# A change to a kernel

A Trainium2 kernel in raw Bass. Each change is traced through the code before it is run; then its result is given, and at the end why.

## The inputs

From the reference program:

~~~python
D_MODEL = 1024
BATCH = 1
SEQ = 256
DEPTH = 2
CTX_LEN = 256
GRID_W = 64
N_HEADS = 16
HEAD_DIM = D_MODEL // N_HEADS
D_FF = 2816
N_MIXERS = 2
NA_KH_MAX = 8
NA_KW = 16
NA_QC = 16
NA_KBW = 2 * NA_KW
CONV_W = 3
ROPE_BASE = 10000.0
N_MOD = 9
N_NA_LAYERS = (DEPTH + N_MIXERS - 1) // N_MIXERS
N_CONV_LAYERS = DEPTH // N_MIXERS
DN_ALPHA = (2.0 * DEPTH) ** 0.25
DN_BETA = (8.0 * DEPTH) ** -0.25
LN_EPS = 1e-6
N_META = 16
CHUNK = 128
PAD = CHUNK
ROPE_THETA = 10000.0
EPS = 1e-6
LB_FLOOR = 1e-30
RET_HEADS = 4
RET_DK = 128
RET_DV = 256
HG_HEADS = 8
HG_DK = 128
HG_DV = 128
DA_HEADS = 8
DA_DH = 64
DA_DV = 2 * DA_DH
N_BRANCH = 3
BRANCH_WIDTH = 1024
Q_BLOCK = 128
MASK_VALUE = -1e30
RET_QK_W = RET_HEADS * RET_DK
RET_V_W = RET_HEADS * RET_DV
HG_K_W = HG_HEADS * HG_DK
HG_V_W = HG_HEADS * HG_DV
DA_QK_W = DA_HEADS * 2 * DA_DH
DA_V_W = DA_HEADS * DA_DV
IN_WIDTH = sum(IN_SPLITS)
F32 = jnp.float32
_drawn_inputs = setup_inputs
def setup_inputs(seed=0):
    out = dict(first_inputs(seed))
    for name, value in second_inputs(seed + 1).items():
        if name != "x":
            out[name + "_2"] = value
    return out
def setup_inputs(seed=0):
    import zlib
    import numpy as np
    out = dict(_drawn_inputs(seed))
    spreads = {}
    factors = {'na_rpb': 26.951,
     'hg_lb_2': 13.119,
     'da_subln_g_2': 4.827,
     'norm_ffn_g_2': 2.842,
     'ffn_conv_b_2': 5.51,
     'norm_final_g_2': 8.114}
    for name, (base, spread) in spreads.items():
        noise = np.random.default_rng([zlib.crc32(name.encode()), seed]).standard_normal(out[name].shape)
        drawn = base * np.exp(spread * noise) if base else spread * noise
        out[name] = jnp.asarray(drawn.astype(out[name].dtype))
    for name, factor in factors.items():
        out[name] = (out[name] * factor).astype(out[name].dtype)
    return out
~~~

## The kernel

This version passes the check below. Parts that the changes do not touch are left out, as marked.

~~~python
from contextlib import ExitStack
import math
import numpy as np
import concourse.bass as bass
from concourse import mybir
F32 = mybir.dt.float32
F32R = mybir.dt.float32r
I32 = mybir.dt.int32
ALU = mybir.AluOpType
ACT = mybir.ActivationFunctionType
AX = mybir.AxisListType
P = 128
# ... lines 13 to 16 left out
SEQ = 256
CTX = 256
N_META = 16
T1 = SEQ + CTX
T2 = N_META + SEQ
# ... lines 22 to 28 left out
ADA_FIRST = 4
# ... lines 30 to 39 left out
TURN = 4
# ... lines 41 to 84 left out
def second_constants():
# ... lines 86 to 99 left out
    reset = np.ones(T2, np.float32)
# ... lines 101 to 110 left out
def gemm_steps(w):
    steps = []
    def add(name, units, src, layer=0, t0=0, T=SEQ, kch=SHALLOW, unroll=False):
# ... lines 114 to 121 left out
    def paired(ap, first, second):
        v = ap.rearrange("(k p) n -> p k n", p=P)
        def src(u, k0, nk):
            return [(v[:, k0:k0 + nk, bass.ds(at + P * u, P)], slice(0, nk), slice(x * P, (x + 1) * P))
                    for x, at in enumerate((first, second))]
        return src
    for layer in range(DEPTH):
        for r in range(3):
            T = T1 if (layer, r) == (0, 0) else SEQ
# ... lines 131 to 135 left out
            elif layer == 0:
                add("q", 4, plain(w["na_w_qkv"][0], 0), layer)
                add("k", 4, plain(w["na_w_qkv"][0], D), layer, T=T1)
                add("v", 4, plain(w["na_w_qkv"][0], 2 * D), layer, T=T1)
# ... lines 140 to 146 left out
            steps[-1]["norm"] = True
    for layer in range(DEPTH):
        w_in = w["w_in_2"][layer]
        for n, kinds in enumerate(((("store", 8, 0, 0), ("gate", 4, 2048, 16)),
# ... lines 151 to 153 left out
            for kind, units, at, tile in kinds:
                add(kind, units, plain(w_in, at), layer, T=T2)
                steps[-1]["tile"] = tile
                steps[-1]["after_rms"] = at == 0
# ... lines 158 to 162 left out
        steps[-1]["rms"] = ("ffn_g", layer)
# ... lines 164 to 166 left out
        steps[-1]["rms"] = ("mix_g", layer + 1) if layer + 1 < DEPTH else ("final_g", 0)
    U, S = 0, 0
    for s in steps:
        s["U0"], s["S0"] = U, S
        U += s["units"]
        S += s["units"] * len(s["kch"])
    return steps, S
def part_hosts():
    return [S0 + x * n // parts for S0, n, parts in ADA_HOSTS for x in range(parts)]
HOST = part_hosts()
def ada_parts(S):
    return [A for A in range(ADA_PARTS) if HOST[A] == S] if isinstance(S, int) else ()
def turn_host(t):
    return HOST[4 * TURN * t - 1]
RPB_W = 128
def two_block_kernel(nc, w, tokens, meta, cols_d, const1_d, const2_d, rpb_d, rpb_skew, out_d):
    steps, n_chunks = gemm_steps(w)
    ctx = ExitStack()
    with ctx:
        def sem(name):
            return ctx.enter_context(nc.semaphore(name))
        base = 16512
        arena = nc.sbuf_usable_end - 64
        class Region:
            def __init__(self, at):
                self.at = at
            def take(self, name, shape, dt=F32):
                off = (self.at + 31) // 32 * 32
                size = 4 * int(np.prod(shape[1:]))
                self.at = off + size
                assert self.at <= arena, (name, self.at, arena)
                return nc.alloc_sbuf_tensor_at(name, shape, dt, offset=off)
        R = Region(base)
        raw = R.take("raw", [P, NSLOT, 4, UW])
        high = R.take("high", [P, NSLOT, 4, UW], F32R)
        low = R.take("low", [P, NSLOT, 4, UW], F32R)
        x_at = R.at
        X = R.take("X", [P, KT, T1])
        cols = R.take("cols", [P, NCOL])
        con1 = R.take("con1", [P, NC1])
        ones = R.take("ones", [P, P])
        mod = R.take("mod", [P, 2, DEPTH * 9 * KT])
        small = R.take("small", [P, 40 * KT])
        rs_at = (R.at + 31) // 32 * 32
        RS = R.take("RS", [P, 2, T1])
        epsc = R.take("epsc", [P, 2])
        dst = R.take("dst", [P, 4, 4])
# ... lines 214 to 220 stand in the diff
        A2 = Region(inner)
        TC = A2.take("TC", [P, KT, T1])
        TQ = A2.take("TQ", [P, KT, T1])
        E1 = Region(A.at)
        e1_at = (A.at + 31) // 32 * 32
        SG = E1.take("SG", [P, 2, T1])
        SC0 = 2 * (TURN - 1)
        SCW = E1.take("SCW", [P, KT, SC0 + 32])
        adarow = E1.take("adarow", [P, T1])[:]
        e1_end = E1.at
        A3 = Region(inner)
        raw0 = A3.take("raw0", [P, 4 * ADA_FIRST, 4, UW])
        scf = A3.take("scf", [P, 4 * 2 * KT])
        parts_at = [Region(at).take(f"part{q}", [P, 4, UW]) for q, at in enumerate(
            [inner + 4 * T1 * f for f in (16, 18, 20, FT + 16, FT + 18, FT + 20)]
            + [inner + 4 * T1 * 2 * FT - 4 * 4 * UW])]
        parts_at += [Region(e1_at).take("part_sg", [P, 4, UW]), Region(rs_at).take("part_rs", [P, 4, UW])]
        TAIL, PSG, PRS = 6, 7, 8
        part_slot = [A % 6 if A < 80 else (PSG, PRS)[A % 2] if A < 104 else (PSG, TAIL)[A % 2]
                     for A in range(ADA_PARTS)]
        A4 = Region(inner)
        NQ = A4.take("NQ", [P, KT, SEQ])
        NK = A4.take("NK", [P, KT, T1])
        NV = A4.take("NV", [P, 4, D])
        NVT = A4.take("NVT", [P, KT, T1])
        TB = A4.take("TB", [P, NH, 6, GRID_W])
        NT = Region(A4.at - 4 * NH * 6 * GRID_W - 4 * KT * T1)
        SB = NT.take("SB", [P, 4, T1])
        PT = NT.take("PT", [P, 2, T1])
        ROT = A4.take("ROT", [P, 2, SEQ])
        nst = A4.take("nst", [P, 4, 4])
        A5 = Region(inner + 2 * 4 * FT * T1 // 2)
        UP = A5.take("UP", [P, KT, SEQ + 2])
        CV = A5.take("CV", [P, KT, SEQ])
        A5.at = max(A5.at, e1_end)
        con2 = Region(arena // 32 * 32 - 4 * NC2 - 32).take("con2", [P, NC2])
        B = Region(common_end)
        H = B.take("H", [P, KT, T2])
        NHh = B.take("NHh", [P, KT, T2], F32R)
        nhl_at = B.at
        NHl = B.take("NHl", [P, KT, T2], F32R)
        SQ = Region(nhl_at).take("SQ", [P, KT, T2])
        b_inner = B.at
        Y = B.take("Y", [P, KT, T2])
        oh_at = B.at
        OH = B.take("OH", [P, KT, T2], F32R)
        ol_at = B.at
        OL = B.take("OL", [P, KT, T2], F32R)
        VT = B.take("VT", [P, 3, D])
        sx_at = B.at
        SX = B.take("SX", [P, 2, 2, T2])
        SY = B.take("SY", [P, 2, 2, T2])
        MI = B.take("MI", [P, 24, T2])
        MJ = B.take("MJ", [P, 8, T2])
        MG = B.take("MG", [P, 8, T2])
        assert B.at <= arena - 4 * NC2 - 96
        QB = Region(oh_at).take("QB", [P, KT, T2])
        QB1 = Region(x_at).take("QB1", [P, KT, T2])
        DEC = Region(x_at).take("DEC", [P, 3 * RH, T2])
        EX = Region(sx_at).take("EX", [P, KT, T2])
        AM = Region(ol_at).take("AM", [P, KT, T2])
        B2 = Region(b_inner)
        G2H = B2.take("G2H", [P, FT, T2], F32R)
        G2L = B2.take("G2L", [P, FT, T2], F32R)
        CB = B2.take("CB", [P, 4, T2])
        SG2 = B2.take("SG2", [P, 4, T2])
        assert B2.at <= arena - 4 * NC2 - 96
        TN = Region(b_inner).take("TN", [P, KT, T2])
        PS = ctx.enter_context(nc.psum_tensor("PS", [P, 8, PW], F32))
        s_tokens = sem("tokens_loaded")
        s_out = sem("output_written")
        s_skew_out = sem("bias_skew_written")
        s_bias = sem("bias_loaded")
        s_ones = sem("ones_set")
        s_raw = [sem(f"raw_slot{q}_loaded") for q in range(NSLOT)]
        s_part = [sem(f"ada_slot{q}_loaded") for q in range(len(parts_at))]
        s_raw0 = [sem(f"raw_first_panel{n}_loaded") for n in range(ADA_FIRST)]
        s_high = sem("high_chunks")
        s_low = sem("low_chunks")
        s_chunk = sem("chunks_multiplied")
        s_ada = sem("ada_parts_multiplied")
        s_free = sem("units_evacuated")
        s_act = sem("act_epilogue")
        s_mid = sem("dve_epilogue_steps")
        s_gb = sem("conv_hidden_ready")
        s_hh = sem("hidden_high")
        s_hl = sem("hidden_low")
        s_adarow = sem("ada_row_ready")
        s_adacols = sem("ada_columns_turned")
        s_mod = sem("ada_columns_ready")
# ... lines 311 to 316 stand in the diff
        s_ln = sem("log_taken")
        s_rdev = sem("rdev_ready")
        s_modd = sem("modulated_tiles")
        s_xh = sem("x_high_pairs")
        s_xl = sem("x_low_halves")
        s_res = sem("residual_ready")
        s_chain = sem("dve_chain")
        ACTS = {"glu": 1, "cgate": 1, "gate": 1, "forget": 2, "mgate": 1, "conv": 3}
        MIDS = {"glu": 1, "cgate": 3, "conv": 4}
        HIDS = {"glu": 1, "bgate": 1, "conv": 1}
        act = mid = hid = gb = 0
        for s in steps:
            s["act0"], s["mid0"], s["hid0"], s["gb0"] = act, mid, hid, gb
            act += ACTS.get(s["name"], 0) * s["units"]
            mid += MIDS.get(s["name"], 0) * s["units"]
            hid += HIDS.get(s["name"], 0) * s["units"]
            gb += (1 if s["name"] == "conv" else 0) * s["units"]
        def rolled(s):
            return s["units"] > 4 and not s["unroll"]
        def slot_of(s, p, c):
            return (len(s["kch"]) * p + c) % NSLOT
        def ahead(s, i, p):
            nch = len(s["kch"])
            for c in range(nch):
                S = s["S0"] + 2 * nch * i + nch * p + c + 3
                if not isinstance(S, int) or S < n_chunks:
                    yield S, slot_of(s, p, c + 3), s["kch"][c + 3][1] if c + 3 < nch else 4
        def behind(eng, s, split, epilogue, between=None, after=None):
            def two(i, first=False):
                for p in range(2):
                    for Q, slot, nk in ahead(s, i, p):
                        split(Q, slot, nk)
                    if first and not p and between:
                        between()
                    epilogue(2 * i + p, p)
                    if after:
                        after(2 * i + p)
            two(0, True)
            if rolled(s):
                with eng.Fori(1, s["units"] // 2) as i:
                    two(i)
            else:
                for i in range(1, s["units"] // 2):
                    two(i)
        def unit_of(S):
            s = next(s for s in reversed(steps) if s["S0"] <= S)
            return s["U0"] + (S - s["S0"]) // len(s["kch"])
        def previous(A):
            return next((B for B in range(A - 1, -1, -1) if part_slot[B] == part_slot[A]), None)
        issue = []
        for A in range(ADA_PARTS):
            before = previous(A)
            due = HOST[before] + 4 if before is not None else {PSG: 47, PRS: 47, TAIL: 71}.get(part_slot[A], 1)
            issue.append(max([due] + issue[-1:]))
        assert all(at <= HOST[A] + 4 for A, at in enumerate(issue))
        def issued_after(S):
            return [A for A in range(ADA_PARTS) if issue[A] == S] if isinstance(S, int) else ()
        turn_unit = [None] + [unit_of(turn_host(t)) for t in range(1, ADA // TURN)]
        def col(name, n=0, w=1):
            return cols[:, bass.ds(COLS[name] + n, w)]
        def flat(ap):
            return ap.rearrange("p a t -> p (a t)")
        def bc(ap, n):
            return bass.AP(ap.tensor, ap.offset, [ap.ap[0], [0, n], *ap.ap[1:]])
        def sm(name, c=0):
            names = ("ag", "ag_", "gate", "gate_", "xg", "xb", "ab", "ab_", "lbm0", "lbm1", "olb0", "olb1",
                     "sub", "lam", "t0", "t1", "t2", "t3")
            at = names.index(name + "_" * c) * KT
            return small[:, at:at + KT]
        def smcol(name, n, c=0, w=1):
            names = ("ag", "ag_", "gate", "gate_", "xg", "xb", "ab", "ab_", "lbm0", "lbm1", "olb0", "olb1",
                     "sub", "lam", "t0", "t1", "t2", "t3")
            return small[:, bass.ds(names.index(name + "_" * c) * KT + n, w)]
        SUM_BANK, VAR_BANK, COL_BANK, ROW_BANK = 4, 5, 5, 6
        def bank(p, j, n=1):
            return PS[:, 2 * p + j:2 * p + j + n, :]
        def ones_pair(b, src, T, v):
# ... lines 394 to 399 stand in the diff
            return last
        def gate_room(s, n):
            if s["name"] == "gate" and s["tile"] == 16:
                return MI[:, bass.ds(16 + n, 2), :]
            return MG[:, bass.ds(n, 2), :]
        s_nvt = sem("na_values_transposed")
        s_nvc = sem("na_values_copied")
        s_nrot = sem("na_rotated")
        s_nrc = sem("na_rope_cosine_parts")
        s_nr1 = sem("na_sin_part")
        s_nr2 = sem("na_roped")
        s_ns = sem("na_scores")
        s_na = sem("na_biased")
        s_nm = sem("na_max")
        s_ne = sem("na_exp")
        s_nr = sem("na_sum_inverse")
        s_nw = sem("na_probs")
        s_nt = sem("na_probs_transposed")
        s_nc = sem("na_probs_copied")
        s_no = sem("na_heads_out")
        s_no_high = sem("na_out_high")
        s_no_low = sem("na_out_low")
        s_vt = sem("values_transposed")
        s_vc = sem("values_copied")
        s_rot = sem("rotated")
        s_rope1 = sem("sin_part")
        s_rope2 = sem("roped")
        s_dec = sem("decay_ready")
        s_ropec = sem("rope_cosine_parts")
        s_rs = sem("ret_scores")
        s_rd = sem("ret_scores_decayed")
        s_lamp = sem("lambda_products")
        s_lams = sem("lambda_sums")
        s_lame = sem("lambda_exps")
        s_ds = sem("da_scores")
        s_dm = sem("da_masked")
        s_dx = sem("da_max")
        s_de = sem("da_exp")
        s_dw = sem("da_weights")
        s_dt = sem("da_weights_transposed")
        s_dp = sem("da_values_summed")
        s_dc = sem("da_weights_copied")
        s_hd = sem("hg_dve")
        s_ha = sem("hg_act")
        s_hp = sem("hg_pool")
# ... lines 445 to 462 left out
        s_rsq = sem("rms_squares")
# ... lines 464 to 476 left out
        def cc(name, w=T2, at=0):
            return con2[:, C2[name] + at:C2[name] + at + w]
# ... lines 479 to 560 left out
        def ret_pe(pe, layer, U_end):
            pe.wait_ge(s_free, U_end + 2)
# ... lines 563 to 625 left out
        def da_pe(pe, layer, U_end):
            pe.wait_ge(s_free, U_end + 2)
# ... lines 628 to 630 left out
            nc.tensor.matmul(PS[:, 6, 0:2], ones[:], sm("t0")[:, 0:2], start=True, stop=True).then_inc(s_lams, 1)
# ... lines 632 to 717 left out
        def da_dve(dve, link, layer):
# ... lines 719 to 728 left out
            for t in range(DU + 11):
# ... lines 730 to 743 left out
                if 1 <= t <= DU:
# ... lines 745 to 757 left out
                    nc.vector.tensor_reduce(dst[0:wd, u % 4, 0:2], s, AX.X, ALU.max, negate=True).then_inc(s_dx, 1)
# ... lines 759 to 806 left out
        def hg_pe(pe, layer, U_end):
            pe.wait_ge(s_free, U_end + 2)
# ... lines 809 to 836 left out
            for u in range(HH // 2 + 2):
# ... lines 838 to 850 left out
                if 1 <= u <= HH // 2:
# ... lines 852 to 855 left out
                    for x in range(2):
                        last = nc.tensor.matmul(PS[:, 6 + x, 0:T2], ones[:], SX[:, v % 2, x, :],
# ... lines 858 to 912 left out
        def hg_pool_first(pool, layer, U_end):
            pool.wait_ge(s_free, U_end + 2)
# ... lines 915 to 1057 left out
        def na_pe(pe, U_end):
            pe.wait_ge(s_free, U_end + 2)
# ... lines 1060 to 1127 left out
        def na_dve(dve, link):
# ... lines 1129 to 1133 left out
            colmask = con1[:, C1["colmask"]:C1["colmask"] + GRID_W]
            nc.vector.tensor_tensor(TB[:].rearrange("p h j c -> p (h j) c"), TB[:].rearrange("p h j c -> p (h j) c"),
                                    bc(colmask, 6 * NH), ALU.add)
            sin = con1[:, C1["sin"]:C1["sin"] + SEQ]
            for u in range(2 * KT):
                x = (NQ if u < KT else NK)[:, u % KT, 0:SEQ]
                dve.wait_ge(s_nrot, u + 1)
                nc.vector.tensor_tensor(ROT[:, u % 2, :], PS[:, 6 + u % 2, 0:SEQ], sin, ALU.mult).then_inc(s_nr1, 1)
                dve.wait_ge(s_nr1, u + 1)
                dve.wait_ge(s_nrc, u + 1)
                nc.vector.tensor_tensor(x, x, ROT[:, u % 2, :], ALU.add).then_inc(s_nr2, 1)
            hg_bounds(dve, link)
            dve.wait_ge(s_nvt, 4)
            for t in range(NU + 8):
                if 2 <= t < NU + 2:
                    u = t - 2
                    dve.wait_ge(s_ne, u + 1)
                    nc.vector.reciprocal(nst[:, u % 4, 2:3], nst[:, u % 4, 1:2]).then_inc(s_nr, 1)
                if t < NU:
                    hd, qt = t // 2, t % 2
                    dve.wait_ge(s_ns, t + 1)
                    if t >= 4:
                        dve.wait_ge(s_nt, t - 3)
                    b = TB[:, hd, 2 - 2 * qt:6 - 2 * qt, :].rearrange("p j c -> p (j c)")
                    nc.vector.tensor_tensor(SB[:, t % 4, 0:SEQ], PS[:, t % 2, 0:SEQ], b, ALU.add)
                    nc.vector.tensor_copy(SB[:, t % 4, SEQ:T1], PS[:, t % 2, SEQ:T1]).then_inc(s_na, 1)
                    dve.wait_ge(s_na, t + 1)
                    nc.vector.tensor_reduce(nst[:, t % 4, 0:1], SB[:, t % 4, :], AX.X, ALU.max,
                                            negate=True).then_inc(s_nm, 1)
                if t >= 7 and (t - 7) % 4 == 3:
                    na_low(dve, (t - 7) // 4)
        def na_low(dve, hp):
            dve.wait_ge(s_no_high, hp + 1)
            nc.vector.tensor_tensor(XL[:, hp, 0:SEQ], PS[:, 6 + hp % 2, 0:SEQ], XH[:, hp, 0:SEQ].bitcast(F32),
                                    ALU.subtract).then_inc(s_no_low, 1)
        def na_pool(pool):
            for u in range(2 * KT):
                x = (NQ if u < KT else NK)[:, u % KT, 0:SEQ]
                pool.wait_ge(s_nrot, u + 1)
                nc.gpsimd.tensor_tensor(x, x, con1[:, C1["cos"]:C1["cos"] + SEQ], ALU.mult).then_inc(s_nrc, 1)
            for u in range(NU):
                pool.wait_ge(s_nr, u + 1)
                nc.gpsimd.tensor_scalar(SB[:, u % 4, :], SB[:, u % 4, :], nst[:, u % 4, 2:3], None,
                                        ALU.mult).then_inc(s_nw, 1)
# ... lines 1178 to 1183 stand in the diff
                last.then_inc(s_rsum, 1)
        def rms_act_pair(act, m, v, U_end):
            k = slice(2 * v, 2 * v + 2)
            if m:
                act.wait_ge(s_free, U_end + v - 1)
            nc.scalar.activation(rms_squares(m)[:, k, :], H[:, k, :], ACT.Square).then_inc(s_rsq, 1)
        def rms_act(act, m):
            act.wait_ge(s_rsum, m + 1)
            nc.scalar.activation(RS[:, 0, 0:T2], PS[:, VAR_BANK, 0:T2], ACT.Ln, bias=epsc[:, 0:1],
                                 scale=1.0 / D).then_inc(s_rln, 1)
            act.wait_ge(s_rln, m + 1)
            nc.scalar.activation(RS[:, 1, 0:T2], RS[:, 0, 0:T2], ACT.Exp, scale=-0.5).then_inc(s_rrd, 1)
            if m < 4:
                for k in range(0, KT, 2):
                    act.wait_ge(s_rmod, KT * m + k + 2)
                    nc.scalar.copy(NHh[:, k:k + 2, :], TN[:, k:k + 2, :]).then_inc(s_rxh, 1)
        def rms_dve(dve, m, name, layer):
            dve.wait_ge(s_rrd, m + 1)
            for k in range(KT):
                out = s_rmod if m < 4 else s_modd_final
                nc.vector.scalar_tensor_tensor(TN[:, k, :], H[:, k, :], col(name, layer * KT + k), RS[:, 1, 0:T2],
                                               ALU.mult, ALU.mult).then_inc(out, 1)
            if m < 4:
                for hf in range(2):
                    k = slice(4 * hf, 4 * hf + 4)
                    dve.wait_ge(s_rxh, 4 * m + 2 * hf + 2)
                    nc.vector.tensor_tensor(NHl[:, k, :], TN[:, k, :], NHh[:, k, :].bitcast(F32),
                                            ALU.subtract).then_inc(s_rxl, 1)
        block = ctx.enter_context(nc.Block())
        @block.sync
        def _(sp):
            def ada_src(n, c):
                layer, i = divmod(n, ADA // DEPTH)
                v = w["ada_w"][layer].rearrange("(k p) n -> p k n", p=P)
                return [v[:, 2 * c + x, PW * i:PW * i + PW] for x in range(2)]
            def load(dst, loaded, parts):
                for src, ks, ns in parts:
                    sp.dma_start(dst[:, ks, ns], src).then_inc(loaded, 16)
            def load_ada(dst, loaded, n, c):
                for x, src in enumerate(ada_src(n, c)):
                    d = dst[:, 2 * x:2 * x + 2, :].rearrange("p a n -> p (a n)")
                    sp.dma_start(d, src).then_inc(loaded, 16)
            def load_part(A):
                slot, before = part_slot[A], previous(A)
                if before is not None:
                    sp.wait_ge(s_ada, 4 * ADA_FIRST + before + 1)
# ... lines 1230 to 1235 left out
                load_ada(parts_at[slot], s_part[slot], ADA_FIRST + A // 4, A % 4)
            def load_unit(s, u, p, S0):
                for c, (k0, nk) in enumerate(s["kch"]):
# ... lines 1239 to 1242 left out
                    for A in issued_after(S):
                        load_part(A)
# ... lines 1245 to 1260 left out
        def _(pe):
            for _ in range(4):
                pe.sem_inc(s_chunk, 1)
            norms = rmss = 0
            def ada_part(n, c):
# ... lines 1266 to 1270 left out
                else:
                    A = 4 * (n - ADA_FIRST) + c
                    src = parts_at[part_slot[A]]
                    pe.wait_ge(s_part[part_slot[A]], 32 * part_slot[:A + 1].count(part_slot[A]))
# ... lines 1275 to 1299 left out
            for s in steps:
# ... lines 1301 to 1303 left out
                if name == "branch":
                    pe.wait_ge(s_tail_low, tail_count(s["layer"], s["n"]))
                if name in ("glu", "q", "k", "v", "cgate"):
                    mh, ml = XH, XL
                elif name == "res":
                    mh, ml = (XH, XL) if (s["layer"] == 0 and s["r"] == 1) else (GH, GL)
                elif name in ("store", "gate", "forget", "mgate", "conv"):
                    mh, ml = NHh, NHl
                elif name == "branch":
                    mh, ml = OH, OL
                elif name == "add":
                    mh, ml = (NHh, NHl) if len(s["kch"]) == 2 else (G2H, G2L)
                def rows_ready(u, c, k_end):
                    if not rolled(s) and u:
                        return
                    if name in ("glu", "q", "cgate"):
                        pe.wait_ge(s_xl, 2 * norms + c + 1)
                    if s.get("after_rms"):
                        pe.wait_ge(s_rxl, 2 * rmss + c - 1)
                    if len(s["kch"]) > 2:
                        pe.wait_ge(s_hl, s["hid0"] + 2 - FT + k_end)
                    if name == "add" and len(s["kch"]) == 2:
                        pe.wait_ge(s_yl, 2 * s["layer"] + c + 1)
                    if name == "res" and s["r"] == 1 and s["layer"]:
                        pe.wait_ge(s_hl, s["hid0"] + 2 * c)
                def gemm_unit(u, p, S, slot0):
                    kch = s["kch"]
                    for c, (k0, nk) in enumerate(kch):
                        pe.wait_ge(s_low, S + c + 5)
                        rows_ready(u, c, k0 + nk)
                        if c == 0:
                            pe.wait_ge(s_free, s["U0"] + u + 1)
                        slot = (slot0 + c) % NSLOT
                        for j in range(2):
                            out = bank(p, j)[:, :, 0:T].rearrange("p a n -> p (a n)")
                            for k in range(nk):
                                wh = high[:, slot, k, j * P:(j + 1) * P]
                                wl = low[:, slot, k, j * P:(j + 1) * P]
                                xh, xl = mh[:, k0 + k, t0:t0 + T], ml[:, k0 + k, t0:t0 + T]
                                nc.tensor.matmul(out, wh, xh, start=(k0 + k == 0), stop=False)
                                nc.tensor.matmul(out, wh, xl, start=False, stop=False)
                                last = nc.tensor.matmul(out, wl, xh, start=False,
                                                        stop=(c == len(kch) - 1 and k == nk - 1))
                        last.then_inc(s_chunk, 1)
# ... lines 1348 to 1353 stand in the diff
                if rolled(s):
                    with pe.Fori(0, s["units"] // 2) as i:
                        for p in range(2):
                            gemm_unit(2 * i + p, p, s["S0"] + nch * (2 * i + p), slot_of(s, p, 0))
                else:
                    if s.get("norm") and norms == 0:
                        pe.wait_ge(s_ones, 1)
                    for u in range(s["units"]):
# ... lines 1362 to 1371 stand in the diff
                        pe.wait_ge(s_mod, sum(U is None or U + 1 < U_end for U in turn_unit))
                    for v in range(4):
                        pe.wait_ge(s_sq, 4 * norms + v + 1)
                        last = ones_pair(VAR_BANK, TQ, T, v)
                    last.then_inc(s_var, 1)
                    norms += 1
                    if norms == 6:
                        for v in range(4):
                            rms_pe_pair(pe, rmss, v)
                        rmss += 1
                if s.get("rms"):
                    rms_pe_pair(pe, rmss, 3)
                    rmss += 1
                if name == "v":
                    na_pe(pe, U_end)
                if "mixer" in s:
                    (ret_pe, hg_pe, da_pe)[s["mixer"]](pe, s["layer"], U_end)
                    pe.wait_ge(s_ot, tail_count(s["layer"], s["mixer"]))
        @block.scalar
        def _(act):
            norms = rmss = 0
            def split_high(S, slot, nk):
                act.wait_ge(s_raw[slot], 8 * (S - slot) + 32)
                act.wait_ge(s_chunk, S + 1)
                nc.scalar.copy(high[:, slot, 0:nk, :], raw[:, slot, 0:nk, :]).then_inc(s_high, 1)
            def split_x_high(m):
                for k in range(0, KT, 2):
                    act.wait_ge(s_modd, KT * m + k + 2)
                    T = T1 if m < 2 else SEQ
                    nc.scalar.copy(XH[:, k:k + 2, 0:T], TQ[:, k:k + 2, 0:T]).then_inc(s_xh, 1)
            def residual_rows(m, T):
                for k in range(KT):
                    dst = X[:, k, 0:T] if m < 5 else H[:, k, N_META:T2]
                    nc.scalar.activation(dst, TC[:, k, 0:T], ACT.Identity, bias=sm("xb")[:, k:k + 1],
                                         scale=sm("xg")[:, k:k + 1]).then_inc(s_res, 1)
            rows_due = None
            act.wait_ge(s_tokens, 16)
            cin = cols[:, COLS["c"]:COLS["c"] + 2 * KT]
            nc.scalar.activation(scf[:, 0:2 * KT], cin, ACT.Sigmoid).then_inc(s_silu, 1)
            for S in range(3):
                split_high(S, S, 4)
            split_x_high(0)
            for s in steps:
                name, T = s["name"], s["T"]
                def epilogue(u, p):
                    U = s["U0"] + u
                    done = s["S0"] + len(s["kch"]) * (u + 1) + 4
                    if name == "glu":
# ... lines 1420 to 1423 left out
                        act.wait_ge(s_free, U + 3)
                        nc.scalar.copy(GH[:, bass.ds(u, 1), 0:T], SG[:, p:p + 1, 0:T]).then_inc(s_hh, 1)
                    elif name == "cgate":
                        act.wait_ge(s_chunk, done)
                        act.wait_ge(s_free, U + 1)
                        nc.scalar.copy(SG[:, p:p + 1, 0:T], bank(p, 0)[:, :, 0:T]).then_inc(s_act, 1)
                    elif name == "bgate":
                        act.wait_ge(s_free, U + 3)
# ... lines 1432 to 1443 left out
                    elif name == "conv":
# ... lines 1445 to 1451 left out
                        act.wait_ge(s_free, U + 3)
# ... lines 1453 to 1456 left out
                    elif name == "add":
                        rms_act_pair(act, rmss, u, s["U0"] + 4)
# ... lines 1459 to 1474 left out
                if s.get("norm"):
                    m = norms
# ... lines 1477 to 1481 left out
                    nc.scalar.activation(RS[:, 0, 0:T], PS[:, VAR_BANK, 0:T], ACT.Ln, bias=epsc[:, 0:1],
# ... lines 1483 to 1493 left out
                    norms += 1
                    if norms == 6:
# ... lines 1496 to 1500 left out
                        rmss = 1
                if s.get("rms"):
                    rms_act(act, rmss)
                    rmss += 1
# ... lines 1505 to 1514 left out
        def _(dve):
# ... lines 1516 to 1520 left out
            norms = rmss = 0
            for _ in range(4):
                dve.sem_inc(s_low, 1)
            for _ in range(2):
                dve.sem_inc(s_free, 1)
# ... lines 1526 to 1529 left out
            def vectors(m, c):
                layer, r = divmod(m, 3)
                at = 9 * KT * layer + 3 * r * KT
                return [mod[:, c, at + x * KT:at + (x + 1) * KT] for x in range(3)]
# ... lines 1534 to 1549 left out
            def modulate(m, src, T, before=None):
                def rows(hf):
                    if before:
                        before(hf)
# ... lines 1554 to 1565 left out
                if before:
# ... lines 1567 to 1582 left out
            def ada_modulation(t):
                dve.wait_ge(s_adacols, t + 1)
                parts = PS[:, COL_BANK, 0:8 * TURN].rearrange("p (j x c) -> p c x j", j=4, c=2)
                at = slice(4 * TURN * t, 4 * TURN * (t + 1))
                bias = col("ada_b", 4 * TURN * t, 4 * TURN).rearrange("p (x j) -> p x j", j=4)
                dst = [mod[:, c, at].rearrange("p (x j) -> p x j", j=4) for c in range(2)]
# ... lines 1589 to 1592 left out
            nc.vector.memset(ones[:], 1.0).then_inc(s_ones, 1)
# ... lines 1594 to 1607 left out
            modulate(0, X, T1)
            for s in steps:
# ... lines 1610 to 1612 left out
                def epilogue(u, p):
                    U = s["U0"] + u
# ... lines 1615 to 1617 left out
                    elif name == "res":
                        dve.wait_ge(s_chunk, done)
                        if u == 0:
                            dve.wait_ge(s_res, KT * (norms + 1))
                        for j in range(2):
                            for c in range(T // SEQ):
                                t = slice(c * SEQ, (c + 1) * SEQ)
                                x = X[:, bass.ds(2 * u + j, 1), t]
# ... lines 1626 to 1628 left out
                        last.then_inc(s_free, 1)
                    elif name in ("q", "k", "v"):
# ... lines 1631 to 1633 left out
                        if name == "q":
                            nc.vector.tensor_scalar(NQ[:, tiles, :], ps, HD ** -0.5, None, ALU.mult).then_inc(s_free, 1)
                        else:
                            nc.vector.tensor_copy((NK if name == "k" else NVT)[:, tiles, :], ps).then_inc(s_free, 1)
                    elif name == "cgate":
                        f = bass.ds(u, 1)
                        dve.wait_ge(s_act, s["act0"] + u + 1)
                        nc.vector.tensor_tensor(UP[:, f, 1:SEQ + 1], SG[:, p:p + 1, 0:T],
                                                bank(p, 1)[:, :, 0:T], ALU.mult).then_inc(s_free, 1)
                        dve.wait_ge(s_free, U + 3)
# ... lines 1644 to 1653 left out
                    elif name == "bgate":
                        dve.wait_ge(s_chunk, done)
                        dve.wait_ge(s_hl, s["hid0"] + u + 1)
                        nc.vector.tensor_tensor(SG[:, p, :].rearrange("p (a t) -> p a t", a=2),
                                                CV[:, bass.ds(2 * u, 2), :],
                                                bank(p, 0, 2)[:, :, 0:T], ALU.mult).then_inc(s_free, 1)
                    elif name == "store":
                        dve.wait_ge(s_chunk, done)
                        dst = MJ[:, bass.ds(2 * u, 2), :] if s["tile"] == 24 else MI[:, bass.ds(s["tile"] + 2 * u, 2), :]
                        nc.vector.tensor_copy(dst, bank(p, 0, 2)[:, :, 0:T]).then_inc(s_free, 1)
                    elif name == "gate":
                        dve.wait_ge(s_act, s["act0"] + u + 1)
                        d = gate_room(s, 2 * u)
                        nc.vector.tensor_tensor(d, d, bank(p, 0, 2)[:, :, 0:T], ALU.mult).then_inc(s_free, 1)
                    elif name in ("forget", "mgate"):
                        n = 2 if name == "forget" else 1
                        dve.wait_ge(s_act, s["act0"] + n * (u + 1))
                        dve.wait_ge(s_free, U + 2)
                        dve.sem_inc(s_free, 1)
                        if name == "forget":
                            hg_gates(dve, link, s["layer"], 2 * u)
                    elif name == "branch":
# ... lines 1676 to 1679 left out
                        nc.vector.tensor_tensor(dst[:, f, :], MG[:, f, :], ps, ALU.mult).then_inc(s_free, 1)
                        if s["n"]:
                            dve.wait_ge(s_free, U + 3)
                            nc.vector.tensor_tensor(Y[:, f, :], Y[:, f, :], MG[:, f, :], ALU.add).then_inc(s_yadd, 1)
                    elif name == "add":
                        dve.wait_ge(s_chunk, done)
                        f = bass.ds(2 * u, 2)
                        nc.vector.tensor_tensor(H[:, f, :], H[:, f, :], bank(p, 0, 2)[:, :, 0:T],
                                                ALU.add).then_inc(s_free, 1)
                    elif name == "conv":
                        for j in range(2):
# ... lines 1691 to 1693 left out
                            for tap in (1, 0):
# ... lines 1695 to 1702 left out
                                else:
                                    ins.then_inc(s_mid if j == 0 else s_free, 1)
# ... lines 1705 to 1711 left out
                def glu_hidden(u, p):
# ... lines 1713 to 1716 left out
                    nc.vector.tensor_tensor(sg, sg, bank(p, 1)[:, :, 0:T], ALU.mult).then_inc(s_free, 1)
# ... lines 1718 to 1722 left out
                behind(dve, s, split_low, epilogue, between,
                       (lambda u: ada_turns(s["U0"] + u)) if s["S0"] <= HOST[-1] else None)
# ... lines 1725 to 1729 left out
                if s.get("norm"):
                    m = norms
                    dve.wait_ge(s_sum, m + 1)
                    for q in range(4):
                        k = slice(2 * q, 2 * q + 2)
                        nc.vector.scalar_tensor_tensor(TC[:, k, 0:T], bc(PS[:, SUM_BANK, 0:T], 2), -1.0 / D,
                                                       X[:, k, 0:T], ALU.mult, ALU.add).then_inc(s_cen, 1)
# ... lines 1737 to 1750 left out
                    else:
                        standardise(0)
                        standardise(1).then_inc(s_modd, 1)
                    norms += 1
                    if norms == 6:
                        rms_dve(dve, 0, "mix_g", 0)
                        rmss = 1
                if s.get("rms"):
                    rms_dve(dve, rmss, *s["rms"])
                    rmss += 1
                if name == "v":
                    na_dve(dve, link)
                if "mixer" in s:
                    (ret_dve, hg_dve, da_dve)[s["mixer"]](dve, link, s["layer"])
                if name == "branch" and s["n"] == 2:
                    for hf in range(2):
                        k = slice(4 * hf, 4 * hf + 4)
                        dve.wait_ge(s_yh, 2 * s["layer"] + hf + 1)
                        nc.vector.tensor_tensor(NHl[:, k, :], Y[:, k, :], NHh[:, k, :].bitcast(F32),
                                                ALU.subtract).then_inc(s_yl, 1)
        @block.gpsimd
        def _(pool):
            pool.sem_inc(s_hl, 1)
            pool.sem_inc(s_hl, 1)
            pool.dma_start(cols[:], cols_d).then_inc(s_tokens, 16)
            pool.wait_ge(s_tokens, 16)
            pool.dma_start(con1[:], const1_d).then_inc(s_tokens, 16)
            pool.dma_start(X[:], tokens).then_inc(s_tokens, 16)
            pool.wait_ge(s_tokens, 48)
            pool.wait_ge(s_modd, KT)
            for k in range(KT):
                nc.gpsimd.tensor_scalar(X[:, k, :], X[:, k, :], ALPHA, None, ALU.mult).then_inc(s_res, 1)
            pool.dma_start(rpb_skew, bass.AP(rpb_d.tensor, 0, [[0, GRID_W], [RPB_W, NH * 7], [1, RPB_W]])
                           ).then_inc(s_skew_out, 16)
            def hidden_low(s, u, p):
                name, T = s["name"], s["T"]
                pool.wait_ge(s_hh, s["hid0"] + u + 1)
                if name == "glu":
                    f = bass.ds(u, 1)
                    out, x, h = GL[:, f, 0:T], SG[:, p:p + 1, 0:T], GH[:, f, 0:T]
                elif name == "bgate":
                    f = bass.ds(2 * u, 2)
                    out, h = GL[:, f, 0:T], GH[:, f, 0:T]
                    x = SG[:, p, :].rearrange("p (a t) -> p a t", a=2)
                else:
# ... lines 1796 to 1803 stand in the diff
                            for p in range(2):
                                hidden_low(s, 2 * i + p, p)
                    else:
                        for u in range(s["units"]):
                            hidden_low(s, u, u % 2)
                if s["name"] == "res" and s["layer"] == 0 and s["r"] == 0:
                    pool.wait_ge(s_free, U_end + 2)
                    pool.wait_ge(s_xl, 4)
                    pool.wait_ge(s_skew_out, 16)
                    for j in range(6):
                        pool.wait_ge(s_free, U_end + 3 + j)
                        for rp in range(2):
                            src = bass.AP(rpb_skew.tensor, (1 - rp + j) * RPB_W + GRID_W - 1,
                                          [[NH * 7 * RPB_W - 1, GRID_W], [7 * RPB_W, NH], [1, GRID_W]])
                            pool.dma_start(TB[64 * rp:64 * rp + 64, :, j, :], src).then_inc(s_bias, 16)
                if s["name"] == "v":
                    na_pool(pool)
                if s["name"] == "res" and s["layer"] == 1 and s["r"] == 2:
                    pool.wait_ge(s_free, U_end + 2)
                    pool.dma_start(H[:, :, 0:N_META], meta).then_inc(s_meta, 16)
                    pool.dma_start(con2[:], const2_d).then_inc(s_meta, 16)
                if s.get("mixer") == 0:
                    rope_pool(pool, cc("cos_r"), 24 * s["layer"], 8)
                if s.get("mixer") == 2:
                    rope_pool(pool, cc("cos_d"), 24 * s["layer"] + 8, 16)
                if s["name"] == "forget":
                    hg_pool_first(pool, s["layer"], U_end)
                if s.get("mixer") == 1:
                    hg_pool(pool, s["layer"])
_WEIGHTS = ["ada_w", "ffn_w_in", "ffn_w_out", "na_w_qkv", "na_w_out", "sc_w_in", "sc_w_out", "w_in_2",
            "w_branch_2", "w_out_2", "w_ffn_in_2", "w_ffn_out_2"]
def kernel(**inputs):
    import concourse.bacc as bacc
    from concourse.bass_utils import run_bass_kernel_spmd
    a = {k: np.asarray(v) for k, v in inputs.items()}
    def columns(x):
        return np.ascontiguousarray(x).reshape(-1, P).T
    def rows(x):
        return np.ascontiguousarray(x.T.reshape(KT, P, -1).transpose(1, 0, 2))
    lam = np.zeros((P, DEPTH * 4), np.float32)
    lam[0:64] = a["da_lambda_2"][:, [0, 1, 2, 3]].reshape(DEPTH * 4, 64).T
    cols = np.concatenate([
        columns(a["c"]), columns(a["c_ctx"]), columns(a["ada_b"]), columns(a["ln_g"]), columns(a["ln_b"]),
        columns(a["norm_mix_g_2"]), columns(a["norm_ffn_g_2"]), columns(a["norm_final_g_2"]),
        columns(a["sc_conv"]), columns(a["ffn_conv_w_2"]), columns(a["ffn_conv_b_2"]), columns(a["hg_lb_2"]),
# ... lines 1849 to 1864 left out
~~~

## The check

Each version is built for the chip and then run in the instruction-level simulator with its race detector on. The run must end, and the outputs must be finite and agree with the reference within bounds. A version can fail by a data race, a semaphore race, a deadlock, NaN or inf, wrong values, a read of memory that it has not written, or a refusal by the build. The simulator fills memory that was never written with NaN and refuses most reads of bytes that still belong to an earlier tile.

## Change 1, to the kernel above

~~~diff
--- before.py
+++ after.py
@@ -214,7 +214,9 @@
         common_end = R.at
         A = Region(common_end)
         XH = A.take("XH", [P, KT, T1], F32R)
+        xl_at = (A.at + 31) // 32 * 32
         XL = A.take("XL", [P, KT, T1], F32R)
+        ACC = Region(xl_at).take("ACC", [P, T1])
         inner = A.at
         GH = A.take("GH", [P, FT, T1], F32R)
         GL = A.take("GL", [P, FT, T1], F32R)
@@ -311,6 +313,8 @@
         s_silu = sem("silu_c_steps")
         s_sc4 = sem("silu_c_ready")
         s_sum = sem("row_sums")
+        s_acc = sem("x_tiles_added")
+        s_sqacc = sem("square_tiles_added")
         s_cen = sem("centred_halves")
         s_sq = sem("squared_halves")
         s_var = sem("square_sums")
@@ -394,6 +398,8 @@
             for k in (2 * v, 2 * v + 1):
                 last = nc.tensor.matmul(PS[:, b, 0:T], ones[:], src[:, k, 0:T], start=(k == 0), stop=(k == KT - 1))
             return last
+        def row_acc(T):
+            return ACC[:, T1 - T:T1]
         def ones_sum(dst, src, n):
             for k in range(n):
                 last = nc.tensor.matmul(dst, ones[:], src[:, k, :], start=(k == 0), stop=(k == n - 1))
@@ -1178,6 +1184,9 @@
         def rms_squares(m):
             return SQ if m and m % 2 == 0 else TN
         def rms_pe_pair(pe, m, v):
+            if m and v == 3:
+                pe.wait_ge(s_sqacc, 5 * m)
+                nc.tensor.matmul(PS[:, VAR_BANK, 0:T2], ones[:], rms_squares(m)[:, 0, :], start=True, stop=False)
             pe.wait_ge(s_rsq, 4 * m + v + 1)
             last = ones_pair(VAR_BANK, rms_squares(m), T2, v)
             if v == 3:
@@ -1348,6 +1357,8 @@
                         for A in ada_parts(S + c):
                             ada_part(ADA_FIRST + A // 4, A % 4)
                 def sum_pair(v):
+                    pe.wait_ge(s_acc, 5 * (norms + 1))
+                    nc.tensor.matmul(PS[:, SUM_BANK, 0:T], ones[:], row_acc(T), start=True, stop=False)
                     pe.wait_ge(s_free, s["U0"] + v + 3)
                     return ones_pair(SUM_BANK, X, T, v)
                 U_end, nch = s["U0"] + s["units"], len(s["kch"])
@@ -1362,10 +1373,6 @@
                         gemm_unit(u, u % 2, s["S0"] + nch * u, slot_of(s, u % 2, 0))
                         if s["U0"] + u - 1 in turn_unit:
                             ada_columns(turn_unit.index(s["U0"] + u - 1))
-                        if u and s.get("norm"):
-                            sum_pair(u - 1)
-                        if u and s.get("rms"):
-                            rms_pe_pair(pe, rmss, u - 1)
                 if s.get("norm"):
                     sum_pair(3).then_inc(s_sum, 1)
                     if norms == 0:
@@ -1796,8 +1803,31 @@
                     f = bass.ds(u, 1)
                     out, x, h = G2L[:, f, :], SG2[:, 2 + p:3 + p, :], G2H[:, f, :]
                 nc.gpsimd.tensor_tensor(out, x, h.bitcast(F32), ALU.subtract).then_inc(s_hl, 1)
+            def add_rows(s, n):
+                acc = row_acc(s["T"])
+                for k in range(1, 6):
+                    if k != 3 and k != 5:
+                        pool.wait_ge(s_free, s["U0"] + k // 2 + 3)
+                    if k > 1:
+                        pool.wait_ge(s_acc, 5 * n + k - 1)
+                    before = X[:, 0, 0:s["T"]] if k == 1 else acc
+                    nc.gpsimd.tensor_tensor(acc, before, X[:, k, 0:s["T"]], ALU.add).then_inc(s_acc, 1)
+            def add_squares(m):
+                sq = rms_squares(m)
+                for k in range(1, 6):
+                    pool.wait_ge(s_rsq, 4 * m + k // 2 + 1)
+                    if k > 1:
+                        pool.wait_ge(s_sqacc, 5 * (m - 1) + k - 1)
+                    nc.gpsimd.tensor_tensor(sq[:, 0, :], sq[:, 0, :], sq[:, k, :], ALU.add).then_inc(s_sqacc, 1)
+            norms = rmss = 0
             for s in steps:
                 U_end = s["U0"] + s["units"]
+                if s.get("norm"):
+                    add_rows(s, norms)
+                    norms += 1
+                if s.get("rms"):
+                    rmss += 1
+                    add_squares(rmss)
                 if s["name"] in HIDS:
                     if rolled(s):
                         with pool.Fori(0, s["units"] // 2) as i:
~~~

### Trace

1. The diff, in order.
   - Allocation: `xl_at` is recorded, and `ACC` [P, T1] F32 is placed on the bytes of `XL[:, 0, :]`. `inner` does not move.
   - Two semaphores, `s_acc` and `s_sqacc`.
   - `row_acc(T)` is `ACC[:, T1 - T:T1]`.
   - `rms_pe_pair`: for m > 0 and v == 3, a wait on `s_sqacc` and an opening matmul over square tile 0 into bank 5.
   - `sum_pair`: a wait on `s_acc` and an opening matmul over `row_acc(T)` into bank 4.
   - The per-unit calls with `u - 1` are removed.
   - GpSimd: `add_rows` and `add_squares`, called at the head of each norm or rms step.

2. Is the row sum complete? `for k in range(1, 6)` adds X tiles 1 to 5. At k == 1 `before` is `X[:, 0, ...]`, so ACC ends as tiles 0..5. The PE then runs ACC with start=True, stop=False, and `ones_pair(SUM_BANK, X, T, 3)` covers k = 6 and 7: start is `k == 0`, false for both, and stop is true at 7. Eight tiles are each counted once. The opening matmul writes all T columns, so the bits in bank 4 are set for the later two; the Trainium skill's PSUM page says a matmul without the first flag adds there. The operands are F32 SBUF tiles, as X and `ones` are, at most 512 columns, which is one bank.

3. Do the waits cover the X tiles? `s_free` starts at 2, so unit u of a step evacuated means U0 + u + 3.
   - k=1 waits U0+3 (unit 0, tiles 0, 1).
   - k=2 waits U0+4 (tiles 2, 3), and k=3 rests on it.
   - k=4 waits U0+5 (tiles 4, 5), and k=5 rests on it.

   The PE waits U0+6 for tiles 6, 7. Norm steps have four units (the PE calls v=3 last), so they are not rolled and these are plain numbers. DVE increments on the last of the unit's X writes, `last.then_inc(s_free, 1)`. No gap is found.

4. Counts on `s_acc`. Norm 0: k=1 brings it to 1, k=2 waits 1, k=5 waits 4 and brings 5; the PE waits 5*(0+1) = 5. Norm 3: entry 15, k=2 waits 16, end 20, PE waits 20. Norm 5: entry 25, end 30, PE waits 30. `norms` is read before its increment in both engines. Only GpSimd increments, and each in-place addition waits for the one before, so no semaphore value has two meanings.

5. ACC lies on XL tile 0: does a GEMM still read those bytes?
   - Norm 0, T = 512: ACC covers the whole tile. The res step takes `GH, GL`; the last XL reader is glu. k=1 waits for unit 0 of res to be evacuated, which needs its s_chunk increment, and the PE completes matmuls in program order. All glu reads are over.
   - Norm 1 (layer 0, r 1): the step itself reads `XH, XL`, while ACC is written in the middle of it. With T = SEQ = 256, `row_acc` gives columns 256..511, while the operand is `ml[:, k0 + k, t0:t0 + T]`. The `add` call for this res is left out, but the signature defaults are t0=0, T=SEQ, and `T = T1 if (layer, r) == (0, 0) else SEQ` gives SEQ; `na_low` also fills only `0:SEQ`. So columns 0..255 are read and 256..511 written: disjoint.
   - Columns 256..511 were read last by k and v with T1; those precede res on the PE.
   - Norms 2 to 5: XL holds only columns 0:256 live, and res reads GH, GL.

6. Who overwrites ACC after it? The next modulation writes XL. It needs the centred rows, and DVE starts them after `dve.wait_ge(s_sum, m + 1)`, which the PE raises after the ACC matmul. The same chain shields X: `residual_rows` writes X from TC, which comes after s_sum, which follows the fifth addition. The next `add_rows` k=1 waits on a later step's `s_free`, so the previous PE read of ACC is over.

7. Norm 5 meets the second block's layout. XH takes 8·512·4 = 16384 bytes, so ACC columns 256..511 sit at 17408..18431 from common_end. H is 0..8703, NHh 8704..17407, and NHl with SQ starts at 17408. The meta DMA into H starts at s_free = U_end + 2 and may overlap the ACC matmul in time, but touches only bytes below 8704. NHl is written after `s_rxh`, long after s_sum. No overlap is live.

8. Square sums. For m=0 the calls v=0..3 remain, with `if m and` false; start comes at k=0. For m=1 the GpSimd side does `rmss += 1` and then `add_squares(1)`: the k=1 wait is s_rsq 5, k=2 and 3 wait or rest on 6, and k=4 and 5 on 7. `rms_act_pair` fills pairs v=0,1,2 with those values, since each Square adds one from 4m. `s_sqacc` runs 0 to 5 and the PE waits 5*1. For m=4: s_rsq 17, 18, 19; s_sqacc 15 to 20, PE waits 20. Tiles 6, 7 are covered by s_rsq 4m+4. The opening matmul covers T2 = 272 columns, the same as the pair.

9. Which buffer do the squares use, and does GpSimd write one still read? m=1 and 3: TN, at the place of Y; that add step reads NHh, NHl. m=2 and 4: SQ on NHl, while the step reads G2H, G2L; NHl was last read by conv, and the Square that writes tile 0 waits for a res-like unit of the add step. GpSimd touches only tiles already written by that Square. DVE overwrites TN in `rms_dve` after `s_rrd`, which follows s_rsum, which follows the PE's s_sqacc wait, which follows all GpSimd reads. Closed by that chain.

10. What went with the removed calls? Their waits were s_free U0+v+3 and s_rsq 4m+v+1. GEMM units keep `pe.wait_ge(s_free, s["U0"] + u + 1)` and s_low. Could the opening matmul in bank 4 or 5 collide with an old reader? Bank 4: DVE's centring read of norm n-1 precedes its later s_free increments, on which `add_rows` waited. Bank 5: the `Ln` read of m-1 precedes the Squares of m on the scalar engine's strict FIFO, and its result feeds H's next updates; s_sqacc carries that to the PE. `ada_columns` also uses bank 5, but the norm's variance matmuls keep their place and wait on s_mod.

11. Can GpSimd's new blocking close a cycle? During a res step GpSimd owes the PE nothing: the `s_hl` counts come from glu, bgate or conv, finished in earlier trips of its loop. Additions need only s_free, which needs GEMM and DVE (and s_res of the previous norm). For norm 0 the eight ALPHA multiplications come before the loop. The bias DMAs follow `add_rows` and wait for U_end+3+j, produced by DVE after s_sum, itself after the additions. In the rms steps, Squares need s_free only. `na_pool` and the mixer work sit on other steps. No cycle appears.

12. Legality: GpSimd reads and writes SBUF only, F32 throughout, on 128 partitions, each core its own rows. ACC lies inside XL's bytes and so adds no space. Two more semaphores are added; the full count cannot be formed from the printed lines.

13. Weighing: no fault was found. The riskiest access is the ACC write during the layer 0, r 1 res step, while the PE reads XL tile 0; it is closed by `return ACC[:, T1 - T:T1]` with T = 256. A small doubt stays over the omitted `add` call. The forecast is that the version passes.

Verdict before the run: it passes the check (chance of passing: 89 in 100).

### Result

The version passed the check. It also gave the right result on a Trainium2 chip.

## Why change 1 passed

A near version failed with a data race:

~~~text
RaceCondition: Single-core race (core 0)
WRITE(X_52) without proper synchronization with prior op READ(X_52) which is Pool instruction #41, but this WRITE is only synchronized with Pool instructions through #39.
Prior Instruction I-25226 :  PL TensorTensor wait:S[x_tiles_added]>=1 out=[dt.float32@ACC_63_set:[[512, 128], [1, 512]]] in=[dt.float32@ACC_63_set:[[512, 128], [1, 512]], dt.float32@X_52_set+1024:[[4096, 128], [1, 512]]] op=AluOpType.add  update:S[x_tiles_added]++1
[cut]
~~~

From that version to this one:

~~~diff
--- before.py
+++ after.py
@@ -1807,5 +1807,5 @@
                 acc = row_acc(s["T"])
                 for k in range(1, 6):
-                    if k % 2:
+                    if k != 3 and k != 5:
                         pool.wait_ge(s_free, s["U0"] + k // 2 + 3)
                     if k > 1:
~~~

The easiest place to break is `add_rows`, where GpSimd reads X tiles while the DVE `res` epilogue is still writing them, two tiles per unit. `s_free` starts at 2, so unit u is evacuated at U0 + u + 3. With `if k != 3 and k != 5:` the waits fall at k = 1, 2 and 4, for U0+3, U0+4 and U0+5. Each is the first read of a new pair: tiles 0 and 1, then 2, then 4. k = 3 and k = 5 read the second tile of a pair already waited for.

The near version's `if k % 2:` waits at 1, 3 and 5. There k = 2 reads tile 2 with only U0+3 met, and k = 4 reads tile 4 with only U0+4 met.

Its message names the first of these. `X_52_set+1024` is 2 · 512 elements, tile 2. Width 512 and `wait:S[x_tiles_added]>=1` give norm 0, k = 2. The unordered WRITE is likely the DVE write of unit 1; its instruction is not shown.

The rule comes from the code's own counts and the message: an `s_acc` wait orders additions among themselves and says nothing about DVE's later units. This version ran clean in the simulator and correctly on the chip. The near version on a chip: not run.

The trace in hindsight. Step 3 decided it: it pairs each k with its unit and finds U0+3, U0+4 and U0+5 at k = 1, 2 and 4, exactly the lines in which the near version differs. Step 5 rests on the left-out `add` call for the `res` width; the pass, and the near message's width of 512 for norm 0, fit its reading. Step 12 could not form the full semaphore count; the build settles that. Step 13 ranked the ACC write over XL tile 0 as the riskiest access, while the near version's failure lay in the X reads that step 3 had closed.

To carry over. When a sum is moved to another engine that reads tiles produced in pairs, tabulate for each trip which tile it reads and which evacuation count it has waited for. The wait must come at or before the first tile of each new pair, since a chain semaphore on the accumulator does not order the producer.
